# A change to a kernel

A Trainium2 kernel in raw Bass. Each change is traced through the code before it is run; then its result is given, and at the end why.

## The inputs

From the reference program:

~~~python
D_MODEL = 1024
BATCH = 1
SEQ = 256
DEPTH = 1
D_MIX = D_MODEL
D_CONV = D_MIX // 2
CONV_GROUPS = 8
D_GLA = D_MIX - D_CONV
GLA_HEADS = 4
HEAD_V = D_GLA // GLA_HEADS
HEAD_K = HEAD_V // 2
D_GLA_K = GLA_HEADS * HEAD_K
GATE_RANK = 16
GATE_NORMALIZER = 16.0
CHUNK = 64
D_FF = 2816
CONV_WIDTH = 3
EPS = 1e-6
SPLIT_SIZES = (D_CONV, D_CONV, D_CONV,
               D_GLA_K, D_GLA_K, D_GLA, D_GLA,
               GATE_RANK, GATE_RANK)
D_IN = sum(SPLIT_SIZES)
QBLK = 128
P_DIM = 256
MLA_HEADS = 8
Q_LORA = 256
KV_LORA = 128
NOPE_D = 64
ROPE_D = 32
V_D = 64
ROPE_THETA = 10000.0
ML_HEADS = 4
ML_HD = 128
ML_W = ML_HEADS * ML_HD
CONV_K = 4
MIX_W = MLA_HEADS * V_D + ML_W
IN_W = Q_LORA + KV_LORA + ROPE_D + ML_W + ML_W + ML_HEADS + ML_HEADS
N_GROUPS = 4
EXPERTS_PER_GROUP = 8
N_EXPERTS = N_GROUPS * EXPERTS_PER_GROUP
TOP_K = 2
D_EXPERT = 256
MOE_BLK = 128
_drawn_inputs = setup_inputs
def setup_inputs(seed=0):
    out = dict(first_inputs(seed))
    for name, value in second_inputs(seed + 1).items():
        if name != "x":
            out[name + "_2"] = value
    return out
def setup_inputs(seed=0):
    import zlib
    import numpy as np
    out = dict(_drawn_inputs(seed))
    spreads = {}
    factors = {'gate_bias_fwd': 2.871,
     'gate_bias_bwd': 2.804,
     'q_norm_g_2': 8.0,
     'kv_norm_g_2': 7.984,
     'conv_b_2': 3.882,
     'b_igate_2': 64.0,
     'mh_norm_g_2': 13.791,
     'ml_skip_2': 24.863,
     'b_router_group_2': 64.0,
     'b_router_expert_2': 42.057,
     'norm_ple_g_2': 64.0,
     'norm_ffn_g_2': 6.189}
    for name, (base, spread) in spreads.items():
        noise = np.random.default_rng([zlib.crc32(name.encode()), seed]).standard_normal(out[name].shape)
        drawn = base * np.exp(spread * noise) if base else spread * noise
        out[name] = jnp.asarray(drawn.astype(out[name].dtype))
    for name, factor in factors.items():
        out[name] = (out[name] * factor).astype(out[name].dtype)
    return out
~~~

## The kernel

This version passes the check below. Parts that the changes do not touch are left out, as marked.

~~~python
from contextlib import ExitStack
import numpy as np
import concourse.bass as bass
from concourse import mybir
F32 = mybir.dt.float32
F32R = mybir.dt.float32r
BF16 = mybir.dt.bfloat16
I32 = mybir.dt.int32
ALU = mybir.AluOpType
ACT = mybir.ActivationFunctionType
AX = mybir.AxisListType.X
P = 128
SEQ = 256
TB = SEQ // P
D = 1024
KD = D // P
# ... lines 17 to 26 left out
A_HEADS = 8
# ... lines 28 to 34 left out
N_EXP, N_GRP, EPG, F_EXP = 32, 4, 8, 256
COLS = 4
CAP = P // COLS
NGRP8 = N_EXP // COLS
MAXR = SEQ // CAP
UPC, DNC = 4, 2
CPG = UPC + DNC
# ... lines 42 to 48 stand in the diff
def build(nc, a, out):
    with ExitStack() as ctx:
        sems = {}
# ... lines 52 to 79 left out
        def at(name, n):
            return n + shared[name][1] if name in shared else n
        def sig(name):
            name = shared[name][0] if name in shared else name
            if name not in sems:
                sems[name] = ctx.enter_context(nc.semaphore(name))
            return sems[name]
        def sb(name, shape, dt=F32):
# ... lines 88 to 95 stand in the diff
        gbc = sb("gbc", [P, D])
        ident = sb("ident", [P, P])
        ones = sb("ones", [P, P])
        zb = sb("zb", [P, 512], BF16)
        mask2 = sb("mask2", [P, 2, P])
        epsc = sb("epsc", [P, 1])
        prow = sb("prow", [P, P])
        par = sb("par", [P, P])
# ... lines 104 to 111 stand in the diff
                    for k, part in enumerate(("high", "low"))]
        def slot(n):
            s = (n % SLOTS) * UNIT
# ... lines 115 to 120 left out
        off = [0]
        def take(n):
            o = off[0]
            off[0] += n
            assert off[0] <= NAR, off
            return arena[:, o:o + n]
        def v3(t, a_):
            return t.rearrange("p (a b) -> p a b", a=a_)
# ... lines 129 to 154 left out
        lr = v3(take(512), 2)
        gup = v3(take(512), 2)
        rmask = take(512)
# ... lines 158 to 193 stand in the diff
        krw = v3(region[:, 0:256], KD)
# ... lines 195 to 216 stand in the diff
        ucol = stat[:, 52:60]
        ufl = small[:, 0:8]
        amx = [small[:, 8 + 2 * q:10 + 2 * q] for q in range(2)]
        asum = [small[:, 12 + 2 * q:14 + 2 * q] for q in range(2)]
        hden = small[:, 16:18]
        mmv = v3(small[:, 18:34], 8)
# ... lines 223 to 259 stand in the diff
        w_in = a["w_in"][0].rearrange("(k p) n -> p k n", p=P)
        w_out = a["w_out"][0].rearrange("(k p) n -> p k n", p=P)
        w_up = a["w_up"][0].rearrange("(k p) n -> p k n", p=P)
# ... lines 263 to 269 left out
        wA = W[:, 5 * UNIT:6 * UNIT][:, 0:KD * 416].rearrange("p (k n) -> p k n", k=KD)
        PAN = [W[:, s * UNIT:(s + 1) * UNIT].rearrange("p (k n) -> p k n", k=KD) for s in range(SLOTS)]
        uq = W[:, 2 * UNIT:2 * UNIT + 1536].rearrange("p (k n) -> p k n", k=2)
# ... lines 273 to 279 stand in the diff
        U = [W[:, s * UNIT:(s + 1) * UNIT].rearrange("p (k g n) -> p k g n", k=KD, g=2) for s in (2, 3)]
        DN = [W[:, 4 * UNIT + s * 2048:4 * UNIT + (s + 1) * 2048].rearrange("p (i n) -> p i n", i=2) for s in (0, 1)]
        KV_AT = (((3, 0), (1, 0), (3, 256)), ((0, 0), (4, 0), (0, 256)))
# ... lines 283 to 286 left out
        def _(sp):
            for b in range(TB):
                sp.dma_start(x_tok[:, b, :], a["x"][0, b * P:(b + 1) * P, :]).then_inc(sig("x_landed"), 16)
            sp.dma_start(wlr, w_in[:, :, C_LR:C_LR + 32], ).then_inc(sig("wlr_landed"), 16)
            for n, (src, width) in enumerate(dense):
                if n == 1:
                    sp.wait_ge(sig("frow_landed"), 16)
                if n >= SLOTS:
                    sp.wait_ge(sig("panel_used"), n - SLOTS + 1)
                sp.dma_start(panel(n, width), src).then_inc(sig(f"landed{n % SLOTS}"), 16)
                if n == 0:
                    for i, name in enumerate(("gate_up_fwd", "gate_up_bwd")):
                        sp.dma_start(gup[0:RANK, i, :], a[name][0]).then_inc(sig("gup_landed"), 16)
            sp.wait_ge(sig("panel_used"), 5)
# ... lines 301 to 304 left out
            def load_down(i, s):
                sp.dma_start(DN[s], w_down[:, bass.ds(i * 2, 2), :]).then_inc(sig(f"down_landed{s}"), 16)
# ... lines 307 to 310 left out
            def reload(i, q):
                sp.wait_ge(sig("up_low"), i * 8 + 4 * q + 4)
                load_up(i * 2 + q + 2, q)
                sp.wait_ge(sig("down_low"), i * 4 + 2 * q + 2)
                load_down(i * 2 + q + 2, q)
            sp.wait_ge(sig("panel_used"), N_D1)
            sp.dma_start(wA, w_in2[:, :, 0:416]).then_inc(sig("a2_landed"), 16)
            sp.wait_ge(sig("x_ready"), 2)
            for dst, src in ((wif, w_in2[:, :, C2_I:C2_I + 8]),
# ... lines 320 to 327 left out
                sp.dma_start(dst, src).then_inc(sig("small_landed"), 16)
# ... lines 329 to 332 left out
            sp.wait_ge(sig("mlp_done"), 1)
            sp.dma_start(PAN[0], w_in2[:, :, C2_XM:C2_XM + 512]).then_inc(sig("xm_landed"), 16)
            sp.dma_start(PAN[1], w_in2[:, :, C2_Z:C2_Z + 512]).then_inc(sig("zw_landed"), 16)
            sp.dma_start(uq, a["w_uq_2"][0].rearrange("(k p) n -> p k n", p=P)).then_inc(sig("uq_landed"), 16)
            sp.dma_start(ukv, a["w_ukv_2"][0]).then_inc(sig("uq_landed"), 16)
            sp.dma_start(wm[:, 0], a["w_mq_2"][0].rearrange("h d e -> d h e")).then_inc(sig("wm_landed"), 16)
            sp.dma_start(wm[:, 1], a["w_mk_2"][0].rearrange("h d e -> d h e")).then_inc(sig("wm_landed"), 16)
            sp.dma_start(wm[:, 2], a["w_mv_2"][0].rearrange("h d e -> d h e")).then_inc(sig("wm_landed"), 16)
            sp.dma_start(PAN[4], w_o[:, :, 0:512]).then_inc(sig("wo0_landed"), 16)
# ... lines 342 to 372 stand in the diff
            pool.memset(ones[:], 1.0).then_inc(sig("cleared"), 1)
            pool.memset(mask2[:], 1.0).then_inc(sig("cleared"), 1)
            pool.memset(epsc[:], EPS).then_inc(sig("cleared"), 1)
# ... lines 376 to 392 left out
            pool.wait_ge(sig("x_ready"), 2)
# ... lines 394 to 398 left out
            for i in range(ROPE // 2):
                inv = float(np.float32(1.0) / np.float32(np.float32(THETA) ** (np.float32(2 * i) / np.float32(ROPE))))
                pool.memset(invrow[0:1, i:ROPE:ROPE // 2], inv).then_inc(sig("cleared2"), 1)
# ... lines 402 to 437 left out
        def _(act):
            def link(ins, count=[0]):
                count[0] += 1
                ins.then_inc(sig("act_chain"), 1)
                act.wait_ge(sig("act_chain"), count[0])
# ... lines 443 to 445 left out
            def norm(r, halves=range(TB)):
                for b in halves:
                    if r == 0:
                        act.wait_ge(sig("x_landed"), 32)
                    else:
                        act.wait_ge(sig("x_ready"), 2 * (r - 1) + b + 1)
                    link(act.activation(junk[:], x_tok[:, b, :], ACT.Square, scale=D ** -0.5,
                                        accum_out=stat[:, 4 * r + b:4 * r + b + 1]))
                    if r == 0 and b == 0:
                        act.wait_ge(sig("cleared"), 8)
                    act.activation(stat[:, 4 * r + 2 + b:4 * r + 3 + b], stat[:, 4 * r + b:4 * r + b + 1], ACT.Sqrt,
                                   bias=epsc[:]).then_inc(sig("std_ready"), 1)
            def post_norm(r):
                for b in range(TB):
                    act.wait_ge(sig("y_done"), 2 * r + b + 1)
                    c = 40 + 4 * r + b
                    link(act.activation(junk[:], ps[:, 4 + 2 * b:6 + 2 * b, :], ACT.Square, scale=D ** -0.5,
                                        accum_out=stat[:, c:c + 1]))
                    act.activation(stat[:, c + 2:c + 3], stat[:, c:c + 1], ACT.Sqrt,
                                   bias=epsc[:]).then_inc(sig("ystd_ready"), 1)
# ... lines 466 to 516 left out
            def conv_mlp(p, q, h, more=True):
# ... lines 518 to 523 left out
                for g, c in ((0, cgt[q]), (1, cvt[q])):
                    for i in range(2):
                        w = cwp[q][:, 6 * g + 3 * i + 1:6 * g + 3 * i + 2]
                        act.activation(c[:, i, :], ps[:, 2 * q + g, 256 * i:256 * i + 256], ACT.Copy,
                                       scale=w).then_inc(sig("centre_done"), 1)
# ... lines 529 to 537 left out
            act.wait_ge(sig("x_ready"), 2)
# ... lines 539 to 541 left out
                conv_mlp(i * 2 + 1, 1, i)
                conv_mlp(i * 2 + 2, 0, i + 1)
# ... lines 544 to 551 stand in the diff
                for n, o in ((QL, 0), (KVL, QL)):
                    c = 48 + 2 * b + (o > 0)
                    link(act.activation(junk[:, 0:n], ps[:, 2 + b, o:o + n], ACT.Square, scale=float(n) ** -0.5,
                                        accum_out=stat[:, c:c + 1]))
            act.activation(stat[:, 48:52], stat[:, 48:52], ACT.Sqrt, bias=epsc[:]).then_inc(sig("cstd_ready"), 1)
# ... lines 557 to 559 left out
            act.activation(gat[0:4, 2, :], gat[0:4, 2, :], ACT.Ln, bias=1.0).then_inc(sig("gln_ready"), 1)
            act.wait_ge(sig("ang_ready"), 1)
            act.activation(cosT[64:96, :], cosT[64:96, :], ACT.Sin).then_inc(sig("cs_ready"), 1)
            act.activation(sinT[64:96, :], sinT[64:96, :], ACT.Sin, scale=sgn[64:96, :]).then_inc(sig("cs_ready"), 1)
# ... lines 564 to 569 left out
            for h in range(M_HEADS):
                act.wait_ge(sig("conv2_done"), at("conv2_done", h + 1))
                act.activation(xcT[:, h, :], xcT[:, h, :], ACT.Silu, bias=par_c("conv_b_2", h)).then_inc(sig("xc_ready"), 1)
# ... lines 573 to 575 left out
            for hp in range(4):
                act.wait_ge(sig("ka_done"), at("ka_done", hp + 1))
                act.copy(kTa[0:64, 2 * hp:2 * hp + 2, :], v3(ps[0:64, 4 + hp, :], 2)).then_inc(sig("kn_ready"), 1)
# ... lines 579 to 595 left out
            for i in range(2 * 4 + 2):
                if i < 8:
# ... lines 598 to 600 left out
                    for hh in range(2):
                        act.activation(sP[i % 2][:, hh, 0:nk], sP[i % 2][:, hh, 0:nk], ACT.Exp,
                                       bias=amx[i % 2][:, hh:hh + 1], accum_out=asum[i % 2][:, hh:hh + 1])\
# ... lines 604 to 610 left out
                if i >= 2 and i % 2 == 1:
                    hp = (i - 2) // 2
                    act.wait_ge(sig("pv_done"), i - 1)
                    act.copy(hT[:, hp, :], ps[:, 4 + hp % 2, 0:256]).then_inc(sig("at_ready"), 1)
            for h in range(M_HEADS):
                act.activation(xcT[:, h, :], xcT[:, h, :], ACT.Copy, scale=par_c("ml_skip_2", h)).then_inc(sig("skip_ready"), 1)
            act.wait_ge(sig("mvar_ready"), 1)
            act.activation(mstd, mstd, ACT.Sqrt, bias=epsc[:]).then_inc(sig("mstd_ready"), 1)
# ... lines 619 to 624 left out
            for name in ("sc_ready", "sg_ready", "ypa_ready", "ypb_ready", "aT_ready"):
                act.sem_inc(sig(name), 1)
            def act_step(n):
                act.wait_ge(sig("upw_used"), n * UPC + 2 * UPC)
                act.activation(sg, ps[:, 2, 0:F_EXP], ACT.Silu).then_inc(sig("sg_ready"), 1)
                act.wait_ge(sig("oht_done"), n + 2)
                act.copy(SC, ps[:, 0, 0:256]).then_inc(sig("sc_ready"), 1)
                act.wait_ge(sig("at_done"), n + 2)
                act.copy(aT, v3(ps[:, 3, 0:256], 2)).then_inc(sig("aT_ready"), 1)
                act.wait_ge(sig("downw_used"), n * DNC + 2 * DNC)
                act.copy(Yp[:, 1, :], ps[:, 2, :]).then_inc(sig("ypb_ready"), 1)
                act.copy(Yp[:, 0, :], ps[:, 3, :]).then_inc(sig("ypa_ready"), 1)
            begun = 0
            for g in range(NGRP8):
                rounds = act.value_load(rint[0:1, g:g + 1], min_val=1, max_val=MAXR)
                with act.Fori(0, rounds) as r:
# ... lines 641 to 653 stand in the diff
                count[0] += 1
                ins.then_inc(sig("dve_chain"), 1)
                dve.wait_ge(sig("dve_chain"), count[0])
# ... lines 657 to 662 left out
            def norm(r, gain):
                for b in range(TB):
                    std = stat[:, 4 * r + 2 + b:4 * r + 3 + b]
                    dve.wait_ge(sig("std_ready"), 2 * r + b + 1)
                    link(dve.reciprocal(std, std))
                    dve.tensor_scalar(hn[:, b, :], x_tok[:, b, :], stat[:, 4 * r + 2 + b:4 * r + 3 + b], None,
                                      ALU.mult).then_inc(sig("hn_ready"), 1)
                for j in range(4):
                    b, h = divmod(j, 2)
                    dve.wait_ge(sig("hT_done"), 4 * r + j + 1)
                    dve.tensor_tensor(hT[:, 4 * h:4 * h + 4, b * P:(b + 1) * P],
                                      ps[:, h, :].rearrange("p (k t) -> p k t", k=4),
                                      par_c(gain, 4 * h, 4).unsqueeze(2).broadcast_to([P, 4, P]),
                                      ALU.mult).then_inc(sig("hT_ready"), 1)
            def post_norm(r):
                dve.wait_ge(sig("gbc_landed"), 16 * (r + 1))
# ... lines 679 to 684 left out
                    dve.tensor_tensor(x_tok[:, b, :], x_tok[:, b, :], hn[:, b, :], ALU.add).then_inc(sig("x_ready"), 1)
# ... lines 686 to 735 left out
            for g in range(4):
                b, hh = divmod(g, 2)
# ... lines 738 to 927 left out
            for i in range(9):
# ... lines 929 to 937 left out
                if i < 8 and i % 2 == 1:
# ... lines 939 to 948 left out
                    dve.tensor_tensor(hmt.rearrange("p b (h e) -> p b h e", h=4)[:, :, h, :], nd[:, :, 0:128],
                                      den.unsqueeze(2).broadcast_to([P, 2, P]), ALU.mult).then_inc(sig("hm_ready"), 1)
# ... lines 951 to 955 left out
            dve.sem_inc(sig("mvar_ready"), 1)
# ... lines 957 to 964 left out
            for b in range(TB):
# ... lines 966 to 970 left out
                dve.tensor_tensor(y, y, szT[:, :, b * P:(b + 1) * P], ALU.mult).then_inc(sig("ym_ready"), 1)
            for b in range(TB):
# ... lines 973 to 985 stand in the diff
            def wide(t, n):
                return t.unsqueeze(2).broadcast_to([P, 2, n])
            def first_max(vals, top, hot, io, n):
                link(dve.tensor_reduce(top, vals, AX, ALU.max))
                link(dve.tensor_tensor(hot, vals, wide(top, n), ALU.is_equal))
                link(dve.scalar_tensor_tensor(hot, hot, -64.0, io, ALU.mult, ALU.add))
# ... lines 992 to 998 stand in the diff
            em = e32[0]
            link(dve.tensor_tensor(em.rearrange("p b (g e) -> p b g e", g=N_GRP),
# ... lines 1001 to 1024 left out
            link(dve.tensor_scalar(rtab[:, 0:8], rtab[:, 0:8], 1.0, None, ALU.add))
            link(dve.tensor_tensor_scan(rtab[:, 8:16], ones[:, 0:8], rtab[:, 0:8], 0.0, ALU.mult, ALU.add))
            dve.tensor_copy(rint, rtab).then_inc(sig("rounds_ready"), 1)
# ... lines 1028 to 1046 stand in the diff
                                      par_c("norm_ffn_g_2", 4 * h, 4).unsqueeze(2).broadcast_to([P, 4, P]),
                                      ALU.mult).then_inc(sig(f"xg{name}_ready"), 1)
                dve.wait_ge(sig("sg_ready"), n + 2)
# ... lines 1050 to 1078 stand in the diff
            pe.wait_ge(sig("rows_landed"), 16)
            pe.transpose(ps[:, 7, 0:NROW], prow[0:NROW, :], ident[0:NROW, 0:NROW])
            pe.wait_ge(sig("frow_landed"), 16)
# ... lines 1082 to 1084 left out
            def norm(r):
                for j in range(4):
                    b, h = divmod(j, 2)
                    pe.wait_ge(sig("hn_ready"), 2 * r + b + 1)
                    if j >= 2:
                        pe.wait_ge(sig("hT_ready"), 4 * r + j - 1)
                    for k in range(4):
                        last = pe.transpose(ps[:, h, k * P:(k + 1) * P], hn[:, b, (4 * h + k) * P:(4 * h + k + 1) * P], ident[:])
                    last.then_inc(sig("hT_done"), 1)
                pe.wait_ge(sig("hT_ready"), 4 * r + 4)
            def landed(n):
                pe.wait_ge(sig(f"landed{n % SLOTS}"), 16 * (n // SLOTS + 1))
            def project_T(n, tile, bank, signal, used=False):
# ... lines 1098 to 1101 left out
                last.then_inc(sig(signal), 1)
# ... lines 1103 to 1140 left out
            for g in range(4):
                b, hh = divmod(g, 2)
# ... lines 1143 to 1173 left out
            for b in range(TB):
                for h in range(HEADS):
                    j, hh = divmod(h, 2)
# ... lines 1177 to 1181 left out
                for c in (2 * b, 2 * b + 1):
                    r = 64 * (c % 2)
                    for d in range(2):
# ... lines 1185 to 1187 left out
                        for h in range(HEADS):
                            j, hh = divmod(h, 2)
# ... lines 1190 to 1292 left out
            pe.sem_inc(sig("xm_used"), 1)
# ... lines 1294 to 1301 left out
            pe.sem_inc(sig("zw_used"), 1)
# ... lines 1303 to 1335 left out
            pe.sem_inc(sig("uq_used"), 1)
# ... lines 1337 to 1366 left out
            pe.sem_inc(sig("wm_used"), 1)
            pe.wait_ge(sig("krope_spread"), 1)
            for i in range(10):
# ... lines 1370 to 1411 left out
                if i >= 2:
# ... lines 1413 to 1426 left out
                    last.then_inc(sig("pv_done"), 1)
# ... lines 1428 to 1433 left out
            pe.wait_ge(sig("ym_ready"), at("ym_ready", 2))
            for b in range(TB):
                for half in range(2):
                    pe.wait_ge(sig(f"wo{half}_landed"), 16)
                    for k in range(KD):
                        last = pe.matmul(ps[:, 4 + 2 * b + half, :], hT[:, k, b * P:(b + 1) * P], PAN[4 + half][:, k, :],
                                         start=(k == 0), stop=(k == KD - 1))
# ... lines 1441 to 1457 stand in the diff
            pe.matmul(ps[:, 3, 64:96], ones[:], e32[3][:, 0, :], start=True, stop=False)
            pe.matmul(ps[:, 3, 64:96], ones[:], e32[3][:, 1, :], start=False, stop=True).then_inc(sig("rank_done"), 1)
            pe.wait_ge(sig("x_ready"), 6)
# ... lines 1461 to 1464 left out
            for name, n in (("gxa_done", 1), ("gxb_done", 1), ("oht_done", 1), ("at_done", 1), ("upw_used", UPC), ("downw_used", DNC)):
                pe.sem_inc(sig(name), n)
            def landed_chunk(n):
                pe.wait_ge(sig(f"ring{n % RING}_landed"), 16 * (n // RING + 1))
            def gather(n):
                pe.wait_ge(sig("oh_ready"), n + 2)
                pe.wait_ge(sig("sc_ready"), n + 1)
                for h, name in ((0, "a"), (1, "b")):
# ... lines 1473 to 1485 stand in the diff
                        k = 2 * j + kk
                        for c in range(COLS):
# ... lines 1488 to 1501 stand in the diff
                    last = pe.transpose(ps[:, 0, b * P:(b + 1) * P], OHW[:, b, :], ident[:])
                last.then_inc(sig("oht_done"), 1)
            def turn_act(n):
                pe.wait_ge(sig("a_ready"), n + 2)
                for f in range(2):
                    last = pe.transpose(ps[:, 3, f * P:(f + 1) * P], atok[:, f * P:(f + 1) * P], ident[:])
                last.then_inc(sig("at_done"), 1)
# ... lines 1509 to 1515 stand in the diff
                                             down_chunk(CPG * g + UPC + f)[:, c, 512 * half:512 * half + 512],
                                             start=(f == 0), stop=(f == 1))
                    last.then_inc(sig("downw_used"), 1)
            def pe_step(n, g):
                gather(n)
                expert_up(n, g)
                scatter(n)
# ... lines 1523 to 1547 stand in the diff
                        last = pe.matmul(ps[:, 4 + 2 * b + half, :], hT[:, k, b * P:(b + 1) * P], wpg[half][:, k, :],
                                         start=(k == 0), stop=(k == KD - 1))
# ... lines 1550 to 1576 left out
~~~

## The check

Each version is built for the chip and then run in the instruction-level simulator with its race detector on. The run must end, and the outputs must be finite and agree with the reference within bounds. A version can fail by a data race, a semaphore race, a deadlock, NaN or inf, wrong values, a read of memory that it has not written, or a refusal by the build. The simulator fills memory that was never written with NaN and refuses most reads of bytes that still belong to an earlier tile.

## Change 1, to the kernel above

~~~diff
--- before.py
+++ after.py
@@ -42,7 +42,9 @@
 NCHUNK = NGRP8 * CPG
 UNIT = 4096
 SLOTS = 6
-RING = SLOTS + 1
+RING = SLOTS + 5
+PLE_AT = 42
+NITEM = NCHUNK + 3
 ROWS = (("norm_mix_pre", 8), ("norm_ffn_pre", 8), ("conv_a", 12), ("gate_bias_fwd", 2), ("gate_bias_bwd", 2),
         ("gla_head_norm", 1), ("norm_mix_g_2", 8), ("q_norm_g_2", 2), ("kv_norm_g_2", 1), ("conv_w_2", 16),
         ("conv_b_2", 4), ("mh_norm_g_2", 4), ("ml_skip_2", 4), ("norm_ffn_g_2", 8), ("norm_ple_g_2", 8))
@@ -88,8 +90,9 @@
             return ctx.enter_context(nc.sbuf_tensor(name, shape, dt))
         ps = ctx.enter_context(nc.psum_tensor("ps", [P, 8, 512], F32))
         x_tok = sb("x_tok", [P, TB, D])
-        hn = sb("hn", [P, TB, D])
-        hT = sb("hT", [P, KD, SEQ])
+        hh = sb("hh", [P, 2 * TB * D])
+        hn = hh[:, 0:TB * D].rearrange("p (b d) -> p b d", b=TB)
+        hT = hh[:, TB * D:2 * TB * D].rearrange("p (k t) -> p k t", k=KD)
         W_at = nc.sbuf_base
         W = sb("W", [P, SLOTS * UNIT])
         junk = sb("junk", [P, D])
@@ -104,8 +107,8 @@
         stat = sb("stat", [P, 64])
         small = sb("small", [P, 48])
         cw = sb("cw", [P, 132])[:]
-        NAR = 19072
-        arena_at = nc.sbuf_base
+        arena_at = -(-nc.sbuf_base // 32) * 32
+        NAR = 19072 - (arena_at // 4 + 19072) % 8
         arena = sb("arena", [P, NAR])
         def split_pair(name, base, word, n):
             return [nc.alloc_sbuf_tensor_at(f"{name}_{part}", [P, n], F32R, offset=base + 4 * (word + k * n)).ap()
@@ -158,36 +161,41 @@
         kot = hn[:, 0, :].rearrange("p (b d j c) -> p b d j c", b=2, d=2, j=2)
         PT = hn[:, 1, :].rearrange("p (b h i) -> p b h i", b=2, h=4)
         off[0] = 0
+        iot = take(SEQ)
+        ustrict = take(P)
+        wr = v3(take(288), KD)
+        brt = take(36)
+        bif = take(2)
+        sgn = take(1)
+        icol = take(1)
+        invrow = take(32)
+        wif = v3(take(64), KD)
+        cwp = [take(12) for _ in range(2)]
+        bns = v3(take(48), 8)
+        ROUTE = off[0]
+        sel4 = v3(take(512), 4)
+        cmask = take(256)
+        amask = take(256)
+        onesr = take(256)
+        posi = onesr
+        ptok = v3(take(512), 2)
+        PTOK = off[0] - 512
+        frow3 = hn[0:44, 0, 0:3 * P].rearrange("r (t c) -> r t c", t=3)
+        FRONT = NAR - 4 * UNIT
+        assert off[0] <= FRONT
+        off[0] = FRONT
         uact = [v3(take(512), 2) for _ in range(2)]
         gact = [v3(take(512), 2) for _ in range(2)]
         cgt = [v3(take(512), 2) for _ in range(2)]
         cvt = [v3(take(512), 2) for _ in range(2)]
-        cwp = [take(12) for _ in range(2)]
-        frow3 = hn[0:44, 0, 0:3 * P].rearrange("r (t c) -> r t c", t=3)
-        assert off[0] <= 4224
-        off[0] = 4224
-        sel4 = v3(take(512), 4)
-        cmask = take(256)
-        amask = take(256)
-        wif = v3(take(64), KD)
-        wr = v3(take(288), KD)
-        brt = take(36)
-        bif = take(2)
-        invrow = take(32)
-        sgn = take(1)
-        icol = take(1)
-        iot = take(SEQ)
-        ustrict = take(P)
-        onesr = take(256)
-        posi = onesr
-        ptok = v3(take(512), 2)
-        off[0] += -(arena_at // 4 + off[0]) % 8
         KEEP = off[0]
+        assert (arena_at // 4 + KEEP) % 8 == 0
         w_up_hl = [v4(t, 4, KD) for t in split_pair("w_up", arena_at, KEEP, 4096)]
         uact_hl = [v4(t, 2, 2) for t in split_pair("uact", arena_at, KEEP + 8192, 1024)]
         hT_hl = [v3(t, KD) for t in split_pair("hT", W_at, 0, 2048)]
         w_dn_hl = [v3(t, 2) for t in split_pair("w_down", W_at, UNIT, 2048)]
         assert KEEP + 8192 + 2048 <= NAR
+        off[0] = KEEP
         cosT = take(256)
         sinT = take(256)
         region = take(1536)
@@ -195,22 +203,25 @@
         uqw = region[:, 256:768].rearrange("p (k h c) -> p k h c", k=2, h=A_HEADS)
         cn = v3(region[:, 768:1536], 2)
         wexp = v3(region, 4)
+        kTa = v3(take(2048), A_HEADS)
+        assert off[0] <= KEEP + UNIT
+        off[0] = KEEP + UNIT
         cT = v3(take(768), 3)
         xmT = v3(take(4 * 259), 4)
+        mkT = v3(take(1024), 4)
+        vext = take(2 * 4 * 129).rearrange("p (b h e) -> p b h e", b=2, h=4)
+        assert off[0] <= KEEP + 2 * UNIT
+        off[0] = KEEP + 2 * UNIT
         szT = v3(take(1024), 4)
         xcT = v3(take(1024), 4)
         mqT = v3(take(1024), 4)
-        mkT = v3(take(1024), 4)
-        vext = take(2 * 4 * 129).rearrange("p (b h e) -> p b h e", b=2, h=4)
-        kTa = v3(take(2048), A_HEADS)
         hmt = v3(take(1024), 2)
         assert off[0] <= NAR
-        off[0] = 0
+        off[0] = FRONT
         qTa = v3(take(2048), A_HEADS)
         v2 = v3(take(1024), 2)
-        bns = v3(take(48), 8)
         gat = v3(take(6 * 128 + 256), 4)
-        assert off[0] <= 4224
+        assert off[0] <= KEEP
         sP = [v3(hn[:, 0, 512 * q:512 * q + 512], 2) for q in range(2)]
         PTs = [v3(hn[:, 1, 512 * q:512 * q + 512], 4) for q in range(2)]
         pm = [junk[:, 384 * q:384 * q + 384] for q in range(2)]
@@ -223,37 +234,49 @@
         mstd = small[:, 34:42]
         ang, angr = hmt[:, 0, 0:256], hmt[:, 0, 256:512]
         rtb = [hmt[:, 1, 0:512], hmt[:, 0, 0:512]]
-        off[0] = 0
-        OH = v3(take(256), 2)
-        OHW = v3(take(256), 2)
-        SC = take(256)
-        aT = v3(take(256), 2)
-        sg = take(256)
-        atok = take(256)
-        off[0] = KEEP
-        xg = v3(take(1024), KD)
-        Yp = v3(take(1024), 2)
+        off[0] = ROUTE
         RK = v3(take(64), 2)
         WK = v3(take(64), 2)
+        rint = take(16).bitcast(I32)
+        TEMP = off[0]
+        rtab = take(16)
         Lg = v3(take(72), 2)
         e32 = [v3(take(64), 2) for _ in range(6)]
         g4 = [v3(take(8), 2) for _ in range(4)]
         sm = [take(2) for _ in range(12)]
         rcnt = take(8)
         rgt = take(56)
-        rtab = take(16)
-        rint = take(16).bitcast(I32)
         pT = v3(take(512), 2)
-        sgate = v3(take(2048), 2)
-        XSLOT = NAR - UNIT
-        assert off[0] <= XSLOT, off
+        assert off[0] <= PTOK
+        hot = v3(arena[:, 256:512], 2)
+        OH = v3(arena[:, 512:768], 2)
+        OHW = v3(arena[:, TEMP:TEMP + 256], 2)
+        atok = arena[:, TEMP + 256:TEMP + 512]
+        assert 768 <= ROUTE and TEMP + 512 <= off[0] - 512
+        sg = arena[:, PTOK:PTOK + 256]
+        aT = v3(arena[:, PTOK + 256:PTOK + 512], 2)
+        SC = mask2[:].rearrange("p a t -> p (a t)")
+        xg = v3(junk[:], KD)
+        Yp = v3(gbc[:], 2)
+        HOMES = [W[:, s * UNIT:(s + 1) * UNIT] for s in range(4)]
+        HOMES += [arena[:, FRONT + s * UNIT:FRONT + (s + 1) * UNIT] for s in range(4)]
+        HOMES += [W[:, s * UNIT:(s + 1) * UNIT] for s in (4, 5)]
+        HOMES += [hh[:]]
+        assert len(HOMES) == RING
         def ring(n):
-            m = n % RING
-            return W[:, m * UNIT:(m + 1) * UNIT] if m < SLOTS else arena[:, XSLOT:XSLOT + UNIT]
+            return HOMES[n % RING]
+        def item(chunk):
+            return chunk + (chunk >= PLE_AT)
+        def chunk_of(n):
+            return n - (n > PLE_AT)
+        PW_ITEM = PLE_AT - 2
+        pw = v3(ring(PW_ITEM)[:, 0:2048], 2)
+        sgate = v3(ring(PLE_AT + 2)[:, 0:2048], 2)
+        assert ring(PLE_AT + 1) is HOMES[RING - 1]
         def up_chunk(n):
-            return ring(n).rearrange("p (c k n) -> p c k n", c=COLS, k=2)
+            return ring(item(n)).rearrange("p (c k n) -> p c k n", c=COLS, k=2)
         def down_chunk(n):
-            return ring(n).rearrange("p (c n) -> p c n", c=COLS)
+            return ring(item(n)).rearrange("p (c n) -> p c n", c=COLS)
         def par_c(name, i, n=1):
             c = col[name] + i
             return par[:, c:c + n]
@@ -273,7 +296,7 @@
         ukv = W[:, 2 * UNIT + 1536:2 * UNIT + 2560]
         wm = W[:, 3 * UNIT:3 * UNIT + 1536].rearrange("p (m h e) -> p m h e", m=3, h=M_HEADS)
         w_moe = a["w_moe"]
-        wple = ring(NCHUNK)[:, 0:2048].rearrange("p (k n) -> p k n", k=2)
+        wple = ring(PLE_AT)[:, 0:2048].rearrange("p (k n) -> p k n", k=2)
         wpg = [ring(NCHUNK + 1 + h).rearrange("p (k n) -> p k n", k=KD) for h in range(2)]
         def panel(n, width=512):
             return slot(n)[:, 0:KD * width].rearrange("p (k n) -> p k n", k=KD)
@@ -342,31 +365,38 @@
             sp.wait_ge(sig("a2_used"), 1)
             sp.dma_start(PAN[5], w_o[:, :, 512:1024]).then_inc(sig("wo1_landed"), 16)
             def load_chunk(n):
-                g, j = divmod(n, CPG)
+                g, j = divmod(chunk_of(n), CPG)
                 sp.dma_start(ring(n), w_moe[g, j]).then_inc(sig(f"ring{n % RING}_landed"), 16)
-            for n, name in enumerate(("xm_used", "zw_used", "uq_used", "wm_used", "wo_used", "wo_used", "wo_used")):
-                sp.wait_ge(sig(name), 1)
+            for n, (name, count) in enumerate((("xm_used", 1), ("zw_used", 1), ("uq_used", 1), ("wm_used", 1),
+                                               ("pv_done", 8), ("pv_done", 8), ("pv_done", 8),
+                                               ("ym_ready", at("ym_ready", 2)), ("wo_used", 1), ("wo_used", 1),
+                                               ("logits_done", at("logits_done", 1)))):
+                sp.wait_ge(sig(name), count)
                 load_chunk(n)
             sp.wait_ge(sig("rounds_ready"), 1)
-            for n in range(RING, NCHUNK + 3):
+            for n in range(RING, NITEM):
                 g, j = divmod(n - RING, CPG)
-                if j == 0 or n == RING:
+                if j == 0:
                     ends = sp.value_load(rint[0:1, 8 + g:9 + g], min_val=1, max_val=NGRP8 * MAXR)
                 if j < UPC:
                     sp.wait_ge(sig("upw_used"), ends * UPC + (j + 1))
                 else:
                     sp.wait_ge(sig("downw_used"), ends * DNC + (j - UPC + 1))
-                if n < NCHUNK:
+                if n == PLE_AT:
+                    sp.dma_start(wple, a["w_ple_2"][0].rearrange("(k p) n -> p k n", p=P)).then_inc(sig(f"ring{n % RING}_landed"), 16)
+                elif n <= NCHUNK:
                     load_chunk(n)
-                elif n == NCHUNK:
-                    sp.dma_start(wple, a["w_ple_2"][0].rearrange("(k p) n -> p k n", p=P)).then_inc(sig(f"ring{n % RING}_landed"), 16)
                 else:
                     h = n - NCHUNK - 1
                     sp.dma_start(wpg[h], w_pg[:, :, 512 * h:512 * h + 512]).then_inc(sig(f"ring{n % RING}_landed"), 16)
-            for b in range(TB):
-                sp.wait_ge(sig("out_ready"), b + 1)
-                sp.dma_start(out[0, b * P:(b + 1) * P, :], hn[:, b, :]).then_inc(sig("stored"), 16)
-            sp.wait_ge(sig("stored"), 32)
+            assert NITEM - 1 - RING < PLE_AT
+            sp.wait_ge(sig("out_ready"), 1)
+            sp.dma_start(out[0, 0:P, :], hn[:, 0, :]).then_inc(sig("stored"), 16)
+            for half in range(2):
+                sp.wait_ge(sig("out_ready"), half + 2)
+                o = slice(512 * half, 512 * half + 512)
+                sp.dma_start(out[0, P:2 * P, o], hn[:, 1, o]).then_inc(sig("stored"), 16)
+            sp.wait_ge(sig("stored"), 48)
         @block.gpsimd
         def _(pool):
             pool.memset(ident[:], 0.0).then_inc(sig("cleared"), 1)
@@ -544,8 +574,6 @@
             conv_mlp(NPAIR - 2, 1, NPAIR // 2 - 1)
             conv_mlp(NPAIR - 1, 0, NPAIR // 2, more=False)
             post_norm(1)
-            act.wait_ge(sig("x_ready"), 4)
-            act.dma_start(gbc[:], a["final_norm_g_2"].rearrange("(a n) -> a n", a=1).broadcast_to([P, D])).then_inc(sig("gbc_landed"), 16)
             norm(2)
             act.wait_ge(sig("c_done"), at("c_done", 2))
             for b in range(TB):
@@ -641,13 +669,24 @@
                     act_step(begun + r)
                 if g + 1 < NGRP8:
                     begun = act.value_load(rint[0:1, 8 + g:9 + g], min_val=1, max_val=NGRP8 * MAXR)
+            act.wait_ge(sig("moe_done"), 2)
+            act.dma_start(gbc[:], a["final_norm_g_2"].rearrange("(a n) -> a n", a=1).broadcast_to([P, D])).then_inc(sig("gbc_landed"), 16)
             norm(4)
             for b in range(TB):
+                act.wait_ge(sig("rple_ready"), b + 1)
                 for half in range(2):
                     act.wait_ge(sig("pg_done"), 2 * b + half + 1)
                     act.activation(sgate[:, b, 512 * half:512 * half + 512], ps[:, 4 + 2 * b + half, :],
-                                   ACT.Sigmoid).then_inc(sig("sgate_ready"), 1)
-                norm(5, (b,))
+                                   ACT.Sigmoid, scale=stat[:, 18 + b:19 + b]).then_inc(sig("sgate_ready"), 1)
+                act.activation(small[:, 42:43], epsc[:], ACT.Sqrt).then_inc(sig("table_ready"), 1)
+                for half in range(2):
+                    act.wait_ge(sig("xo_ready"), 2 * b + half + 1)
+                    o = (slice(None), b, slice(512 * half, 512 * half + 512))
+                    act.activation(junk[:, 512 * half:512 * half + 512], x_tok[o], ACT.Square, scale=D ** -0.5,
+                                   accum_out=small[:, 34 + 2 * b + half:35 + 2 * b + half]).then_inc(sig("xsq_ready"), 1)
+                act.wait_ge(sig("ms_ready"), b + 1)
+                act.activation(stat[:, 22 + b:23 + b], small[:, 38 + b:39 + b], ACT.Sqrt,
+                               bias=epsc[:]).then_inc(sig("fstd_ready"), 1)
         @block.vector
         def _(dve):
             def link(ins, count=[0]):
@@ -973,13 +1012,25 @@
                 dve.wait_ge(sig("y2_done"), at("y2_done", b + 1))
                 dve.tensor_tensor(x_tok[:, b, :], x_tok[:, b, :],
                                   ps[:, 4 + 2 * b:6 + 2 * b, :].rearrange("p a b -> p (a b)"), ALU.add).then_inc(sig("x_ready"), 1)
-            norm(3, "norm_ffn_g_2")
+            def turned(r, gain):
+                for j in range(4):
+                    b, h = divmod(j, 2)
+                    dve.wait_ge(sig("hT_done"), 4 * r + j + 1)
+                    dve.tensor_tensor(hT[:, 4 * h:4 * h + 4, b * P:(b + 1) * P],
+                                      ps[:, j, :].rearrange("p (k t) -> p k t", k=4),
+                                      par_c(gain, 4 * h, 4).unsqueeze(2).broadcast_to([P, 4, P]),
+                                      ALU.mult).then_inc(sig("hT_ready"), 1)
+            turned(3, "norm_ffn_g_2")
+            for b in range(TB):
+                dve.wait_ge(sig("std_ready"), 2 * 3 + b + 1)
+                link(dve.reciprocal(stat[:, 14 + b:15 + b], stat[:, 14 + b:15 + b]))
             dve.memset(RK, -1.0).then_inc(sig("rt_clear"), 1)
             dve.memset(WK, 0.0).then_inc(sig("rt_clear"), 1)
             dve.wait_ge(sig("rt_clear"), at("rt_clear", 2))
             dve.wait_ge(sig("logits_done"), at("logits_done", 1))
-            link(dve.tensor_tensor(Lg, ps[:, 2, 0:72].rearrange("p (b n) -> p b n", b=2),
-                                   brt.unsqueeze(1).broadcast_to([P, 2, 36]), ALU.add))
+            for b in range(TB):
+                link(dve.scalar_tensor_tensor(Lg[:, b, :], ps[:, 0, 36 * b:36 * b + 36], stat[:, 14 + b:15 + b], brt,
+                                              ALU.mult, ALU.add))
             gl_, el_ = Lg[:, :, 0:N_GRP], Lg[:, :, N_GRP:36]
             io4 = iot[:, 0:N_GRP].unsqueeze(1).broadcast_to([P, 2, N_GRP])
             io32 = iot[:, 0:N_EXP].unsqueeze(1).broadcast_to([P, 2, N_EXP])
@@ -992,7 +1043,7 @@
                 link(dve.tensor_reduce(sm[11], hot, AX, ALU.min))
                 link(dve.tensor_tensor(hot, hot, wide(sm[11], n), ALU.is_equal))
             dve.wait_ge(sig("pT_done"), at("pT_done", 1))
-            dve.tensor_copy(pT, v3(ps[:, 0, :], 2)).then_inc(sig("pT_ready"), 1)
+            dve.tensor_copy(pT, v3(ps[:, 1, :], 2)).then_inc(sig("pT_ready"), 1)
             first_max(gl_, sm[0], g4[0], io4, N_GRP)
             dve.tensor_tensor(g4[1], gl_, wide(sm[0], N_GRP), ALU.subtract).then_inc(sig("gsub_ready"), 1)
             link(dve.tensor_scalar(g4[2], g4[0], -NEG, NEG, ALU.mult, ALU.add))
@@ -1028,19 +1079,23 @@
             dve.memset(Yp, 0.0).then_inc(sig("step_clear"), 1)
             dve.memset(SC, 0.0).then_inc(sig("step_clear"), 1)
             dve.wait_ge(sig("rounds_ready"), 1)
-            for name in ("oh_ready", "ohw_ready", "xga_ready", "xgb_ready", "a_ready"):
+            for name in ("hot_ready", "oh_ready", "ohw_ready", "xga_ready", "xgb_ready", "a_ready"):
                 dve.sem_inc(sig(name), 1)
             def dve_step(n, g, r):
                 e0 = COLS * g
                 rank = RK[:, :, e0:e0 + COLS].unsqueeze(3).broadcast_to([P, 2, COLS, CAP])
                 wt = WK[:, :, e0:e0 + COLS].unsqueeze(3).broadcast_to([P, 2, COLS, CAP])
                 slots = iot[:, bass.ds(r * CAP, CAP)].unsqueeze(1).unsqueeze(1).broadcast_to([P, 2, COLS, CAP])
-                oh4, ohw4 = (t.rearrange("p b (c s) -> p b c s", c=COLS) for t in (OH, OHW))
+                hot4, oh4, ohw4 = (t.rearrange("p b (c s) -> p b c s", c=COLS) for t in (hot, OH, OHW))
+                scale = stat[:, 14:16].unsqueeze(2).broadcast_to([P, 2, COLS * CAP])
+                dve.wait_ge(sig("oh_ready"), n + 1)
+                dve.wait_ge(sig("ohw_ready"), n + 1)
+                dve.tensor_tensor(hot4, slots, rank, ALU.is_equal).then_inc(sig("hot_ready"), 1)
+                dve.wait_ge(sig("hot_ready"), n + 2)
                 dve.wait_ge(sig("gxb_done"), n + 1)
-                dve.tensor_tensor(oh4, slots, rank, ALU.is_equal).then_inc(sig("oh_ready"), 1)
-                dve.wait_ge(sig("oh_ready"), n + 2)
+                dve.tensor_tensor(OH, hot, scale, ALU.mult).then_inc(sig("oh_ready"), 1)
                 dve.wait_ge(sig("oht_done"), n + 1)
-                dve.tensor_tensor(ohw4, oh4, wt, ALU.mult).then_inc(sig("ohw_ready"), 1)
+                dve.tensor_tensor(ohw4, hot4, wt, ALU.mult).then_inc(sig("ohw_ready"), 1)
                 for h, name in ((0, "a"), (1, "b")):
                     dve.wait_ge(sig(f"gx{name}_done"), n + 2)
                     dve.tensor_tensor(xg[:, 4 * h:4 * h + 4, :], v3(ps[:, h, :], 4),
@@ -1050,29 +1105,40 @@
                 dve.tensor_tensor(atok, sg, ps[:, 2, F_EXP:2 * F_EXP], ALU.mult).then_inc(sig("a_ready"), 1)
             begun = 0
             for g in range(NGRP8):
+                if g == NGRP8 - 1:
+                    for q in range(4):
+                        b, half = divmod(q, 2)
+                        dve.wait_ge(sig("pw_done"), q + 1)
+                        dve.tensor_copy(pw[:, b, 512 * half:512 * half + 512], ps[:, q % 2, :]).then_inc(sig("pw_ready"), 1)
                 rounds = dve.value_load(rint[0:1, g:g + 1], min_val=1, max_val=MAXR)
                 with dve.Fori(0, rounds) as r:
                     dve_step(begun + r, g, r)
                 if g + 1 < NGRP8:
                     begun = dve.value_load(rint[0:1, 8 + g:9 + g], min_val=1, max_val=NGRP8 * MAXR)
-            dve.wait_ge(sig("moe_done"), 1)
-            for b in range(TB):
+            for b in range(TB):
+                dve.wait_ge(sig("moe_done"), b + 1)
                 dve.tensor_tensor(x_tok[:, b, :], x_tok[:, b, :],
                                   ps[:, 4 + 2 * b:6 + 2 * b, :].rearrange("p a b -> p (a b)"), ALU.add).then_inc(sig("x_ready"), 1)
-            norm(4, "norm_ple_g_2")
-            for b in range(TB):
-                dve.wait_ge(sig("pw_done"), b + 1)
+            turned(4, "norm_ple_g_2")
+            for b in range(TB):
+                dve.wait_ge(sig("std_ready"), 2 * 4 + b + 1)
+                dve.reciprocal(stat[:, 18 + b:19 + b], stat[:, 18 + b:19 + b]).then_inc(sig("rple_ready"), 1)
+            dve.wait_ge(sig("pw_ready"), 4)
+            for b in range(TB):
                 for half in range(2):
                     dve.wait_ge(sig("sgate_ready"), 2 * b + half + 1)
                     o = (slice(None), b, slice(512 * half, 512 * half + 512))
-                    link(dve.tensor_tensor(sgate[o], sgate[o], ps[:, 2 * b + half, :], ALU.mult))
-                    last = dve.tensor_tensor(x_tok[o], x_tok[o], sgate[o], ALU.add)
-                last.then_inc(sig("x_ready"), 1)
+                    link(dve.tensor_tensor(sgate[o], sgate[o], pw[o], ALU.mult))
+                    dve.tensor_tensor(x_tok[o], x_tok[o], sgate[o], ALU.add).then_inc(sig("xo_ready"), 1)
+                dve.wait_ge(sig("xsq_ready"), 2 * b + 2)
+                dve.tensor_tensor(small[:, 38 + b:39 + b], small[:, 34 + 2 * b:35 + 2 * b], small[:, 35 + 2 * b:36 + 2 * b],
+                                  ALU.add).then_inc(sig("ms_ready"), 1)
                 dve.wait_ge(sig("gbc_landed"), 48)
-                dve.wait_ge(sig("std_ready"), 11 + b)
+                dve.wait_ge(sig("fstd_ready"), b + 1)
                 link(dve.reciprocal(stat[:, 22 + b:23 + b], stat[:, 22 + b:23 + b]))
-                dve.scalar_tensor_tensor(hn[:, b, :], x_tok[:, b, :], stat[:, 22 + b:23 + b], gbc[:],
-                                         ALU.mult, ALU.mult).then_inc(sig("out_ready"), 1)
+                for o in ((slice(0, D),), (slice(0, 512), slice(512, D)))[b]:
+                    dve.scalar_tensor_tensor(hn[:, b, o], x_tok[:, b, o], stat[:, 22 + b:23 + b], gbc[:, o],
+                                             ALU.mult, ALU.mult).then_inc(sig("out_ready"), 1)
         @block.tensor
         def _(pe):
             pe.wait_ge(sig("ident_ready"), 1)
@@ -1441,17 +1507,26 @@
                 last.then_inc(sig("y2_done"), 1)
             pe.wait_ge(sig("y2_done"), at("y2_done", 2))
             pe.sem_inc(sig("wo_used"), 1)
-            norm(3)
-            for b in range(TB):
+            def turn_x(r):
+                for j in range(4):
+                    b, h = divmod(j, 2)
+                    pe.wait_ge(sig("x_ready"), 2 * (r - 1) + b + 1)
+                    for k in range(4):
+                        last = pe.transpose(ps[:, j, k * P:(k + 1) * P], x_tok[:, b, (4 * h + k) * P:(4 * h + k + 1) * P], ident[:])
+                    last.then_inc(sig("hT_done"), 1)
+            turn_x(3)
+            for b in range(TB):
+                pe.wait_ge(sig("hT_ready"), 4 * 3 + 2 * b + 2)
                 for k in range(KD):
-                    last = pe.matmul(ps[:, 2, 36 * b:36 * b + 36], hT[:, k, b * P:(b + 1) * P], wr[:, k, :],
+                    last = pe.matmul(ps[:, 0, 36 * b:36 * b + 36], hT[:, k, b * P:(b + 1) * P], wr[:, k, :],
                                      start=(k == 0), stop=(k == KD - 1))
             last.then_inc(sig("logits_done"), 1)
             for k in range(2):
                 for b in range(TB):
-                    last = pe.transpose(ps[:, 0, 256 * k + P * b:256 * k + P * b + P], ptok[:, b, k * P:(k + 1) * P], ident[:])
+                    last = pe.transpose(ps[:, 1, 256 * k + P * b:256 * k + P * b + P], ptok[:, b, k * P:(k + 1) * P], ident[:])
             last.then_inc(sig("pT_done"), 1)
             pe.wait_ge(sig("sel_ready"), at("sel_ready", 1))
+            pe.wait_ge(sig("hT_ready"), 4 * 3 + 4)
             pe.matmul(ps[:, 3, 0:32], ustrict, e32[3][:, 0, :], start=True, stop=True)
             pe.matmul(ps[:, 3, 32:64], ones[:], e32[3][:, 0, :], start=True, stop=False)
             pe.matmul(ps[:, 3, 32:64], ustrict, e32[3][:, 1, :], start=False, stop=True)
@@ -1473,13 +1548,13 @@
                     pe.wait_ge(sig(f"xg{name}_ready"), n + 1)
                     for k in range(4 * h, 4 * h + 4):
                         for b in range(TB):
-                            last = pe.matmul(ps[:, h, (k % 4) * P:(k % 4 + 1) * P], hn[:, b, k * P:(k + 1) * P], OH[:, b, :],
+                            last = pe.matmul(ps[:, h, (k % 4) * P:(k % 4 + 1) * P], x_tok[:, b, k * P:(k + 1) * P], OH[:, b, :],
                                              start=(b == 0), stop=(b == 1))
                     last.then_inc(sig(f"gx{name}_done"), 1)
             def expert_up(n, g):
                 pe.wait_ge(sig("ypb_ready"), n + 1)
                 for j in range(UPC):
-                    landed_chunk(CPG * g + j)
+                    landed_chunk(item(CPG * g + j))
                     if j % 2 == 0:
                         pe.wait_ge(sig("xga_ready" if j == 0 else "xgb_ready"), n + 2)
                     for kk in range(2):
@@ -1488,14 +1563,14 @@
                             last = pe.matmul(ps[CAP * c:CAP * c + CAP, 2, :], xg[:, k, CAP * c:CAP * c + CAP],
                                              up_chunk(CPG * g + j)[:, c, kk, :], start=(k == 0), stop=(k == KD - 1))
                     last.then_inc(sig("upw_used"), 1)
-            def scatter(n):
+            def scatter(n, signal="scatter_done"):
                 pe.wait_ge(sig("ypa_ready"), n + 1)
                 pe.wait_ge(sig("ypb_ready"), n + 1)
                 for b in range(TB):
                     for half in range(2):
                         last = pe.matmul(ps[:, 4 + 2 * b + half, :], SC[:, b * P:(b + 1) * P], Yp[:, half, :],
                                          start=False, stop=True, skip_group_check=True)
-                last.then_inc(sig("scatter_done"), 1)
+                    last.then_inc(sig(signal), 1)
             def turn(n):
                 pe.wait_ge(sig("ohw_ready"), n + 2)
                 for b in range(TB):
@@ -1509,7 +1584,7 @@
             def expert_down(n, g):
                 pe.wait_ge(sig("aT_ready"), n + 2)
                 for f in range(DNC):
-                    landed_chunk(CPG * g + UPC + f)
+                    landed_chunk(item(CPG * g + UPC + f))
                     for half, bank in ((1, 2), (0, 3)):
                         for c in range(COLS):
                             last = pe.matmul(ps[CAP * c:CAP * c + CAP, bank, :], aT[:, f, CAP * c:CAP * c + CAP],
@@ -1523,25 +1598,32 @@
                 turn(n)
                 turn_act(n)
                 expert_down(n, g)
+            def ple_product(done):
+                pe.wait_ge(sig("pT_ready"), at("pT_ready", 1))
+                landed_chunk(PLE_AT)
+                pe.wait_ge(sig("sc_ready"), done + 1)
+                pe.wait_ge(sig("xgb_ready"), done + 1)
+                for q in range(4):
+                    b, half = divmod(q, 2)
+                    if q >= 2:
+                        pe.wait_ge(sig("pw_ready"), q - 1)
+                    for k in range(2):
+                        last = pe.matmul(ps[:, q % 2, :], pT[:, k, b * P:(b + 1) * P], wple[:, k, 512 * half:512 * half + 512],
+                                         start=(k == 0), stop=(k == 1))
+                    last.then_inc(sig("pw_done"), 1)
+                pe.wait_ge(sig("pw_ready"), 4)
             begun = 0
             for g in range(NGRP8):
+                if g == NGRP8 - 1:
+                    ple_product(begun)
                 rounds = pe.value_load(rint[0:1, g:g + 1], min_val=1, max_val=MAXR)
                 with pe.Fori(0, rounds) as r:
                     pe_step(begun + r, g)
                 begun = pe.value_load(rint[0:1, 8 + g:9 + g], min_val=1, max_val=NGRP8 * MAXR)
-            scatter(begun)
-            pe.wait_ge(sig("scatter_done"), begun + 1)
-            pe.sem_inc(sig("moe_done"), 1)
-            norm(4)
-            pe.wait_ge(sig("pT_ready"), at("pT_ready", 1))
-            landed_chunk(NCHUNK)
-            for b in range(TB):
-                for half in range(2):
-                    for k in range(2):
-                        last = pe.matmul(ps[:, 2 * b + half, :], pT[:, k, b * P:(b + 1) * P], wple[:, k, 512 * half:512 * half + 512],
-                                         start=(k == 0), stop=(k == 1))
-                last.then_inc(sig("pw_done"), 1)
-            for b in range(TB):
+            scatter(begun, "moe_done")
+            turn_x(4)
+            for b in range(TB):
+                pe.wait_ge(sig("hT_ready"), 4 * 4 + 2 * b + 2)
                 for half in range(2):
                     landed_chunk(NCHUNK + 1 + half)
                     for k in range(KD):
~~~

### Trace

1. Hunks in order.
- RING goes from 7 to 11, PLE_AT is 42, NITEM is 51.
- hn and hT become halves of one tensor `hh`.
- `arena_at` is rounded to 32 bytes and NAR shrinks by at most 7 words.
- The arena is laid out afresh. Routing and step buffers move to its front or onto mask2, junk and gbc. HOMES has eleven slots.
- `item`/`chunk_of` insert the PLE load.
- SP prefetch waits, the refill loop and the stores change.
- The final gbc load moves behind `moe_done`. The ACT tail is rewritten.
- DVE gets `turned`, `hot`, `pw` and the new tail.
- PE gets `turn_x`, logits in bank 0, pT in bank 1, x_tok as gather operand, `ple_product`, and `moe_done` inside scatter.

2. Arena front by hand: iot 0–256, ustrict to 384, wr to 672, brt 708, bif 710, sgn 711, icol 712, invrow 744, wif 808, cwp 832, bns 880. ROUTE = 880. Then sel4 1392, cmask 1648, amask 1904, onesr 2160, ptok 2672, so PTOK = 2160. FRONT = NAR−16384 is at least 2681, so the assert holds. KEEP = FRONT+4096, and NAR was chosen so that arena_at/4+NAR is a multiple of 8, so the alignment assert holds. The last slot is szT, xcT, mqT and hmt, 4096 words, ending exactly at NAR. Slot 6 needs 768+1036+1024+1032 = 3860. Slot 5 needs 256+256+1536+2048 = 4096. All fit.

3. Does `arena_at` name the true arena base? The allocator's rounding is not printed. Even if it were off by under 32 bytes, the split pairs keep their mutual offsets and end about 2048 words before NAR, so nothing beyond is hit.

4. Routing buffers: RK 944, WK 1008, rint 1024 = TEMP, rtab 1040, Lg 1112, e32 1496, g4 1528, sm 1552, rcnt 1560, rgt 1616, pT 2128. OHW is 1024–1280 and atok 1280–1536, both clear of pT and rint. `hot` 256–512 covers ustrict and wr, OH 512–768 covers wr, brt, bif, sgn, icol, invrow and wif. Are these still read? ustrict is last read before `rank_done`, wr before `logits_done`, brt in the Lg operation; steps start after `rounds_ready`. sg and aT cover ptok, whose transposes precede the `upw_used` increments on PE that ACT waits for. RK's memset over sel4 follows `turned(3)`, hence y2 and all attention.

5. Are junk, gbc and mask2 free? xg on junk: ACT's last Square in norm(3) precedes `std_ready` 8, which DVE waits for. The next junk write is norm(4), after `x_ready` 7, itself after `moe_done` 1, which the last scatter increments after every PE read of xg. gbc: the DMA waits `moe_done` 2, by which time Yp reads are complete. The third landing gives 48, as DVE expects. mask2's readers are in left-out lines of earlier phases; the printed lines show none after y2.

6. Prefetch. Items 0–3 wait as before. Items 4, 5, 6 overwrite qTa/v2/gat, cosT/region/kTa and cT/xmT/mkT/vext, and wait `pv_done` 8. ACT waits `pv_done` i−1 with i up to 9, so 8 is the last, at PE trip 9. DVE makes hm on odd i < 8, so PE's work on vext and mkT comes before trip 9. The lines in between are left out. Item 7 takes szT, xcT, hmt and waits `ym_ready` 2, the last shown reader. Items 8 and 9 are PAN[4] and PAN[5], free at `wo_used`. Item 10 is hh: hT is last read by logits, and hn is no longer used by norm(3).

7. Refill. n = 11: divmod(0,6), value_load at j = 0, wait ends·4+1; the initial increment of 4 plus (ends−1)·4+1 matches. n = 42: divmod(31,6) = (5,1), home 9; PE waits ring9 ≥ 16·4, items 9, 20, 31, 42, four. n = 43: chunk 42, home 10. n = 49, 50: homes 5 and 6; the displaced items are 38 and 39, both below PLE_AT, so group and j equal the item's. ring5 has items 5, 16, 27, 38, 49, five, and the wait is 80. n = 48 is chunk 47. Correct.

8. `pw` is home 40 % 11 = 7, chunk 40 = group 6, first down chunk. DVE writes it after `pw_done`, which PE increments after all of group 6; no item 51 exists. sgate is home 0, item 44, group 7, written after the gate matmul, so it is dead by then.

9. `ple_product` writes banks 0 and 1. Bank 0's last reader is ACT's SC copy: `sc_ready` starts at 1, so done+1 covers it. `xgb_ready` done+1 covers DVE on both banks. q = 2 waits `pw_ready` 1, q = 3 waits 2, and the end waits 4 before gather. DVE's four waits sit at the same group boundary, so no cycle forms.

10. PSUM at routing. turn_x(3) writes banks 0–3 after `x_ready` 5 and 6. Logits for b = 0 need `hT_ready` 14, so banks 0 and 1 are evacuated. pT in bank 1 is later. Rank in bank 3 waits for 16. The second `start=True` in bank 0 clears only bits, as the Trainium skill's PSUM page states, and the b = 0 group is complete.

11. Values. The router and the gather defer the rstd: Lg multiplies by stat[14+b], and OH multiplies hot by the same. OHW uses unscaled hot, right for routing weights. The PLE gate applies stat[18+b] as the Sigmoid scale after `rple_ready`.

12. dve_step trip 0: oh/ohw ≥ 1 come from the sem_inc, hot to 2, OH after `gxb_done` 1, OHW after `oht_done` 1. Next trip, hot's rewrite waits for both readers' completions. Clean.

13. Tail. The adds read banks 4–5 after `moe_done` 1 while PE fills 6–7: separate banks. turn_x(4) uses banks 0–3, whose last ACT reads end before ypa/ypb. `xo_ready`, `xsq_ready`, `ms_ready` and `fstd_ready` form a chain: b = 1's junk writes follow `ms_ready` 1. small 34–42 overlaps only dead mstd. `table_ready` is never waited on, and its scratch is never read. Stores: out_ready 1, 2, 3 and stored 48 agree.

14. Semaphores: four more rings and eight new names against the 256 on the core, of which some are reserved. The present count is in left-out lines; a `shared` table hints that it is not small.

15. The forecast is a pass. The riskiest new access is the chunk load into arena homes 4–6, closed by `("pv_done", 8)` as far as the printed lines show; the residual risks are an unseen late reader there and the semaphore count.

Verdict before the run: it passes the check (chance of passing: 77 in 100).

### Result

The version passed the check. It also gave the right result on a Trainium2 chip.

## Why change 1 passed

A near version failed with a data race:

~~~text
RaceCondition: Single-core race (core 0)
WRITE(arena) without proper synchronization with prior op READ(w_up_high_49) which is PE instruction #574, but this WRITE is only synchronized with PE instructions through #548.
Prior Instruction I-3421 :  PE Matmult out=[dt.float32@ps_set:[[4096, 128], [1, 256]]] in=[dt.float32r@hT_low_54_set:[[2048, 128], [1, 256]], dt.float32r@w_up_high_49_set:[[4096, 128], [1, 128]]] start_tensor_calc=False stop_tensor_calc=False tile_size=(128, 128) tile_position=(0, 0) 
[cut]
~~~

From that version to this one:

~~~diff
--- before.py
+++ after.py
@@ -108,5 +108,5 @@
         small = sb("small", [P, 48])
         cw = sb("cw", [P, 132])[:]
-        arena_at = nc.sbuf_base
+        arena_at = -(-nc.sbuf_base // 32) * 32
         NAR = 19072 - (arena_at // 4 + 19072) % 8
         arena = sb("arena", [P, NAR])
~~~

The weakest place is the pair of names for the same bytes. `split_pair` puts `w_up_hl` at `base + 4 * (word + k * n)` with base `arena_at`, while the `take` views start wherever the allocator really put `arena`. Both agree only if `arena_at` is the true start, and `arena_at = -(-nc.sbuf_base // 32) * 32` makes it so, given an allocator that rounds up to 32 bytes (likely; its code is not printed).

The near version kept `arena_at = nc.sbuf_base`. If the true base lay up to 31 bytes higher, `w_up_high` began below word `KEEP` of the real arena. Change 1 puts `cvt[1]` directly below `KEEP` with no gap, and ACT rewrites it in `conv_mlp`. The message pairs `WRITE(arena)` with PE's read of `w_up_high_49`, ordered only through PE #548 and not #574. The writer is not named; `cvt[1]` is likely.

The kernel before the change also used the raw base. There the words below `KEEP` were `ptok` and 0 to 7 words of padding, which likely protected it. The asserts on `KEEP` cannot see the error, since they use the same `arena_at`. The overlap follows from the code and the message once the allocator rounds the base up, and that rounding is not printed.

The trace in hindsight. Step 3 asked the right question and closed it wrongly: "Even if it were off by under 32 bytes ... so nothing beyond is hit". The upper end does have room: `KEEP + 10240` against `NAR = KEEP + 12288`, 2048 words. The lower end has none: `cvt[1]` ends at `KEEP`, and the near version likely raced there. Recounting the other steps found no false number. Steps 5, 6 and 14 rested on left-out lines: late readers of `mask2`, of the buffers under homes 4 to 6, and the semaphore total. The pass leaves no reported race or build refusal there. Step 15 named a load as riskiest and missed the base.

To carry over. When a layout change moves buffers beside an alias placed by absolute address, check that the alias's base is the tensor's true aligned start, and look at the neighbour below the alias as well as above it.
